# A change to a kernel

A Trainium2 kernel in raw Bass. Each change is traced through the code before it is run; then its result is given, and at the end why.

## The inputs

From the reference program:

~~~python
D_MODEL = 1024
BATCH = 1
SEQ = 1024
DEPTH = 1
CHUNK = 64
N_META = 16
D_MIX = D_MODEL
D_A = D_MIX // 2
HEAD_A = 64
H_A = D_A // HEAD_A
LORA_W = 64
LORA_A = 64
LORA_G = 128
DECAY_SCALE = math.exp(-0.5)
GN_EPS_A = 64e-5
D_B = D_MIX - D_A
H_B = 4
HEAD_B = D_B // H_B
ROPE_BASE = 10000.0
GN_EPS_B = 1e-5
P_A = 3 * D_A + LORA_W + LORA_A + LORA_G
P_B = 4 * D_B
P_IN = P_A + P_B
N_GROUPS = 4
EXPERTS_PER_GROUP = 8
N_EXPERTS = N_GROUPS * EXPERTS_PER_GROUP
TOP_K = 2
D_EXPERT = 512
MOE_BLOCK = 128
NORM_EPS = 1e-6
kernel_name = 'hybrid_rwkv7_retention_hmoe'
_drawn_inputs = setup_inputs
def setup_inputs(seed: int = 0) -> dict:
    key = jax.random.key(seed)
    ks = iter(jax.random.split(key, 32))
    f32 = jnp.float32
    nrm = lambda shape, scale: jax.random.normal(next(ks), shape, f32) * scale
    D = D_MODEL
    return {
        'x': nrm((BATCH, SEQ, D), 1.0),
        'meta_tokens': nrm((N_META, D), 1.0),
        'norm_mix': 1.0 + nrm((DEPTH, D), 0.02),
        'w_in': nrm((DEPTH, D, P_IN), D ** -0.5),
        'shift_mu': jax.random.uniform(next(ks), (DEPTH, P_A), f32, 0.1, 0.9),
        'decay_w0': jax.random.uniform(next(ks), (DEPTH, D_A), f32, -3.0, 3.0),
        'decay_up': nrm((DEPTH, LORA_W, D_A), 0.5 * LORA_W ** -0.5),
        'iclr_a0': nrm((DEPTH, D_A), 0.5),
        'iclr_up': nrm((DEPTH, LORA_A, D_A), 0.5 * LORA_A ** -0.5),
        'gate_up': nrm((DEPTH, LORA_G, D_A), LORA_G ** -0.5),
        'k_k': 0.85 + nrm((DEPTH, D_A), 0.05),
        'k_a': 1.0 + nrm((DEPTH, D_A), 0.05),
        'r_k': nrm((DEPTH, D_A), 0.1),
        'ln_w_a': 1.0 + nrm((DEPTH, D_A), 0.02),
        'ln_b_a': nrm((DEPTH, D_A), 0.02),
        'gn_w_b': 1.0 + nrm((DEPTH, D_B), 0.02),
        'w_out': nrm((DEPTH, D_MIX, D), D_MIX ** -0.5),
        'norm_ffn': 1.0 + nrm((DEPTH, D), 0.02),
        'router_group_w': nrm((DEPTH, D, N_GROUPS), D ** -0.5),
        'router_group_b': nrm((DEPTH, N_GROUPS), 0.01),
        'router_expert_w': nrm((DEPTH, D, N_EXPERTS), D ** -0.5),
        'router_expert_b': nrm((DEPTH, N_EXPERTS), 0.01),
        'moe_w_gate': nrm((DEPTH, N_EXPERTS, D, D_EXPERT), D ** -0.5),
        'moe_w_up': nrm((DEPTH, N_EXPERTS, D, D_EXPERT), D ** -0.5),
        'moe_w_down': nrm((DEPTH, N_EXPERTS, D_EXPERT, D), D_EXPERT ** -0.5),
        'norm_final': 1.0 + nrm((D,), 0.02),
    }
def setup_inputs(seed=0):
    import zlib
    import numpy as np
    out = dict(_drawn_inputs(seed))
    spreads = {}
    factors = {'k_k': 12.132,
     'ln_w_a': 11.381,
     'ln_b_a': 12.337,
     'gn_w_b': 9.553,
     'router_group_b': 19.445,
     'router_expert_b': 21.707,
     'norm_final': 7.85,
     'norm_ffn': 3.857}
    for name, (base, spread) in spreads.items():
        noise = np.random.default_rng([zlib.crc32(name.encode()), seed]).standard_normal(out[name].shape)
        drawn = base * np.exp(spread * noise) if base else spread * noise
        out[name] = __import__('jax').numpy.asarray(drawn.astype(out[name].dtype))
    for name, factor in factors.items():
        out[name] = (out[name] * factor).astype(out[name].dtype)
    return out
~~~

## The kernel

This version passes the check below. Parts that the changes do not touch are left out, as marked.

~~~python
from contextlib import ExitStack
import math
import numpy as np
import concourse.bass as bass
from concourse import mybir
F32, F32R, I32 = mybir.dt.float32, mybir.dt.float32r, mybir.dt.int32
ACT = mybir.ActivationFunctionType
ALU = mybir.AluOpType
X = mybir.AxisListType.X
P = 128
D = 1024
KD = D // P
# ... lines 13 to 23 left out
N_GROUPS, PER_GROUP, NE = 4, 8, 32
NR = N_GROUPS + NE
DE = 512
KE = DE // P
# ... lines 28 to 48 left out
def block_columns(kind, i):
    one = lambda at: np.arange(at, at + P)
# ... lines 51 to 53 left out
    return one({"r": 0, "k": DA, "v": 2 * DA, "w": 3 * DA, "g": 3 * DA + P, "rv": PA + 2 * DB, "rg": PA + 3 * DB}[kind] + i * P)
# ... lines 55 to 121 left out
def fills():
    order = []
    for q in range(5):
        if q > 0:
            order += [(name, q - 1, f) for name in ("g", "a", "bh", "kh", "v", "gate") for f in range(2)]
        if q < 4:
            order += [("rn", q, f) for f in range(2)]
    order += [("kd", p, a, f) for p in range(2) for a in range(2) for f in range(2)]
    order += [("rg", i, f) for i in range(4) for f in range(2)]
    order += [("rv", i, f) for i in range(4) for f in range(2)]
    return {name: i for i, name in enumerate(order)}
FILL = fills()
# ... lines 134 to 140 stand in the diff
    with ExitStack() as top:
        sems = {}
        def sem(name):
            if name not in sems:
                sems[name] = nc.alloc_semaphore(name=name)
            return sems[name]
        for name in KEPT:
            sem(name)
        def free_sems():
            names = [n for n in sems if n not in KEPT]
            nc.clear_and_free_semaphores([sems.pop(n) for n in names])
            nc.all_engine_barrier()
# ... lines 153 to 158 left out
        h2_dram = scr("h2_rows", (SEQ, D))
        u2_dram = scr("u2_rows", (SEQ, D))
        y_dram = scr("y_slots", (NBLK * P, D))
# ... lines 162 to 172 left out
        def two_names(stack, name, shape, dt, other, other_shape, other_dt=F32):
# ... lines 174 to 176 left out
            return first, nc.alloc_sbuf_tensor_at(other, other_shape, other_dt, offset=at)
        first_at, fm1, m_fm = project(nc, d, locals())
        free_sems()
        hot, e_max, r_of = tile(top, "hot", [P, 2, NTX, NE]), tile(top, "e_max", [P, 2, NTX]), tile(top, "r_of", [P, 2, NTX])
        slot_row, count = tile(top, "slot_row", [P, NBLK], I32), tile(top, "count", [P, NE])
        route_consts = tile(top, "route_consts", [P, NROUTE])
        def route_cst(name):
            a, b = ROUTE_AT[name]
            return route_consts[:, a:b]
        slots, weight = tile(top, "slots", [P, 2, NTX], I32), tile(top, "weight", [P, 2, NTX])
        extra = tile(top, "extra", [1, 1 + EXTRA], I32)
        gap = -nc.sbuf_base % 512
        if gap:
            tile(top, "up_to_the_line", [P, gap // 4])
# ... lines 191 to 196 stand in the diff
        first_x = [nc.alloc_sbuf_tensor_at(f"first_x{b}", [P, D], F32, offset=weights_at + 9 * MATRIX + b * 4 * D) for b in range(2)]
        x_hi, x_lo = (nc.alloc_sbuf_tensor_at(n, [P, KD, P], F32R, offset=weights_at + 9 * MATRIX + (2 + i) * 4 * D) for i, n in enumerate(("x_hi", "x_lo")))
        mix(nc, d, locals())
        free_sems()
        dispatch_and_experts(nc, d, out, locals())
ZEROS_FROM = 4
SOLVE_US = {("v", 3): 9.0, ("bonus", 3): 4.0, 16: 1.5}
for n_, first_, last_ in ((17, 9.0, 1.2), (18, 1.5, 1.0), (19, 9.0, 1.2), (20, 2.0, 1.0), (21, 9.0, 1.2), (22, 2.0, 1.0), (23, 8.0, 1.2),
                          (24, 8.0, 1.2), (25, 8.0, 1.2), (26, 8.0, 1.2), (27, 9.0, 2.0), (28, 12.0, 0.0), (29, 12.0, 0.0)):
    SOLVE_US[n_], SOLVE_US["low", n_] = first_, last_
def solve_steps():
    cost = lambda i: 2 * (i * (C - 1 - i) / 956 + 0.2)
# ... lines 209 to 224 left out
def project(nc, d, env):
    sem, tile, ps, ident, consts, half, cst = (env[k] for k in ("sem", "tile", "ps", "ident", "consts", "half", "cst"))
    two_names, fm_dram, tm_dram, tm_meta_dram, decay = (env[k] for k in ("two_names", "fm_dram", "tm_dram", "tm_meta_dram", "decay"))
    y_dram, gram_dram, inv_dram = env["y_dram"], env["gram_dram"], env["inv_dram"]
    with ExitStack() as s:
# ... lines 230 to 257 left out
        tri = nc.alloc_sbuf_tensor_at("triangles", [P, C, C], F32, offset=solve_at)
        assert C * C <= 4 * TOK
        early_terms, late_terms = e_neg[:, 0:D], ln_rows[:].rearrange("p i c -> p (i c)")
        gram = cum[:, 0:2 * NTX * C].rearrange("p (n c) -> p n c", c=C)
        fm1 = nc.alloc_sbuf_tensor_at("fm1", [P, FM_ALL, P], F32, offset=first_at)
        m_fm = nc.alloc_sbuf_tensor_at("m_fm", [P, 12, N_META], F32, offset=first_at + 4 * FM_ALL * P)
# ... lines 264 to 280 left out
        h_in = [tm[:, 0, :]] + [ap[:, 0:D] for ap in (k, tw, ta, cum, e_neg, kk, k2, b)]
        squares = [ap[:, 0:D] for ap in (k_d, b_d, k_h, r, v)]
# ... lines 283 to 309 left out
        with nc.Block() as block:
            @block.sync
            def _(sp):
# ... lines 313 to 345 left out
                sp.dma_start(consts[:, P:], d["consts"][:, P:]).then_inc(sem("consts_loaded"), 16)
# ... lines 347 to 351 left out
                for n in range(1, NB):
# ... lines 353 to 357 left out
                    if ZEROS_FROM <= n < ZEROS_FROM + EXTRA:
                        block_at = (NE + n - ZEROS_FROM) * P
                        sp.dma_start(y_dram[block_at:block_at + P, :].rearrange("p (a c) -> p a c", c=2 * P),
                                     zero[:].unsqueeze(1).to_broadcast([P, D // (2 * P), 2 * P])).then_inc(sem("zero_stored"), 16)
# ... lines 362 to 459 left out
            def _(act):
                def square(t):
                    w = N_META if t == 0 else P
                    act.wait_ge(sem(f"h_loaded{t}"), 16)
                    act.activation(squares[t % 5][0:w, :], h_in[t][0:w, :], ACT.Square, scale=D ** -0.5,
# ... lines 465 to 520 left out
                def exps(q):
                    act.wait_ge(sem("cum_ready"), q + 1)
                    act.activation(e_neg[:], cum[:], ACT.Exp, scale=0.5 * DECAY).then_inc(sem("e_neg_ready"), 1)
                    act.activation(e_x[:, :, 1:C + 1], by_chunk(cum), ACT.Exp, scale=-0.5 * DECAY).then_inc(sem("e_in_ready"), 1)
                    act.activation(e_m[:, 1:N_META + 1], cum[:, 0:N_META], ACT.Exp, scale=-0.5 * DECAY).then_inc(sem("e_in_ready"), 1)
# ... lines 526 to 735 left out
            def _(dve):
# ... lines 737 to 753 left out
                def low_rows(t):
# ... lines 755 to 757 left out
                    dve.tensor_tensor(four(u_lo[:, :, tile_cols(t)]), ps[:, b_:b_ + 2, 0:4 * w].rearrange("p a (k t) -> p a k t", k=4),
                                      four(u_hi[:, :, tile_cols(t)].bitcast(F32)), ALU.subtract).then_inc(sem("u_lo_ready"), 1)
                def low(n):
                    dve.wait_ge(sem("w_hi_ready"), n + 1)
                    dve.tensor_tensor(w_lo[n % 3][:], w_raw[n % 3][:], w_hi[n % 3][:].bitcast(F32), ALU.subtract
# ... lines 763 to 940 left out
                def rope(j):
# ... lines 942 to 960 left out
                    dve.tensor_tensor(o1[:, cols], o1[:, cols], t1[:, cols], ALU.subtract).then_inc(sem("rope_ready"), 1)
# ... lines 962 to 975 left out
                dve.wait_ge(sem("consts_loaded"), 16)
# ... lines 977 to 1045 left out
            def _(pe):
# ... lines 1047 to 1195 left out
                pe.wait_ge(sem("consts_loaded"), 16)
# ... lines 1197 to 1238 left out
                pe.wait_ge(sem("zr_done"), UNIT_NO[NB - 1, 2] + 1 - N_SH)
                turn_block(("rv", 3), rv[1])
                keep_busy(pe, ps, cst, 3, 3)
    return first_at, fm1, m_fm
LAST_HALF = 1
COUNT_BANK, ROWS_BANK = 2, 3
GATE_CUT, DOWN_CUT = 6, 3
def mix(nc, d, env):
    sem, tile, ps, ident, cst = (env[k] for k in ("sem", "tile", "ps", "ident", "cst"))
    fm_dram, tm_dram, tm_meta_dram, h2_dram, u2_dram, y_dram, half, logits, decay = (
        env[k] for k in ("fm_dram", "tm_dram", "tm_meta_dram", "h2_dram", "u2_dram", "y_dram", "half", "logits", "decay"))
    hot, e_max, r_of, slot_row, count, route_consts, route_cst = (
# ... lines 1251 to 1256 stand in the diff
        def sb(name, *shape, dt=F32):
            if nc.sbuf_base <= first_at < nc.sbuf_base + 4 * math.prod(shape):
                tile(s, "first_features", [P, (first_at - nc.sbuf_base) // 4 + FM_ALL * P + 12 * N_META])
            return tile(s, name, [P, *shape], dt)
        assert nc.sbuf_base == weights_at
        tm, m_tm = sb("tm", QM_ROW + 1, DA), sb("m_tm", len(TM_META), DA)
        inverse = sb("inverse", 2, DA)
        rb_t, ak_t = tm[:, RB_ROW, :], tm[:, QM_ROW, :]
        assert NTX % 2 == 0 and nc.sbuf_base == weights_at + 2 * 4 * KD * DE
        v_even, gate_bonus, rk_t = sb("v_even", DA), sb("gate_bonus", 2, DA), sb("rk_t", DA)
        w_hi = tile(s, "w_out_hi", [P, KD, D], F32R)
        w_lo, w_raw = env["two_names"](s, "w_out_lo", [P, KD, D], F32R, "w_out_raw", [P, KD, D])
        assert nc.sbuf_base <= first_at
        a_hi, a_lo, b_hi, b_lo = (sb(n, 4, P, dt=F32R) for n in ("a_hi", "a_lo", "b_hi", "b_lo"))
        assert nc.sbuf_base == weights_at + 7 * MATRIX
        router_w, logit_parts, add_parts = sb("router_w", KD, C), sb("logit_parts", P), sb("add_parts", NR)
        gain, router_b, ffn_gain = sb("norm_ffn_rows", D), sb("router_b", NR), sb("ffn_gain", KD)
        h_in, h2, u2, h2_t = sb("h_res", D), sb("h2", D), sb("u2", D), sb("h2_t", KD, P)
# ... lines 1275 to 1321 left out
        with nc.Block() as block:
            @block.sync
            def _(sp):
# ... lines 1325 to 1342 left out
                for name in ("m_fm_loaded", "fm_a_loaded", "fm_r_loaded1", "fm_q_loaded"):
                    sp.sem_inc(sem(name), 16)
# ... lines 1345 to 1382 left out
                sp.dma_start(w_raw[:, 0:4, :], w_rows[:, 0:4, :]).then_inc(sem("w_out_loaded0"), 16)
                load_tm(1, "gate", "bonus")
                sp.dma_start(gain[:], d["norm_ffn"].partition_broadcast(P)).then_inc(sem("router_loaded"), 16)
                sp.dma_start(ffn_gain[:], d["ffn_gain"]).then_inc(sem("router_loaded"), 16)
                sp.dma_start(router_b[:, 0:N_GROUPS], d["router_group_b"].partition_broadcast(P)).then_inc(sem("router_loaded"), 16)
                sp.dma_start(router_b[:, N_GROUPS:NR], d["router_expert_b"].partition_broadcast(P)).then_inc(sem("router_loaded"), 16)
                sp.dma_start(router_w[:, :, 0:N_GROUPS], d["router_group_w"].rearrange("(k p) n -> p k n", p=P)).then_inc(sem("router_loaded"), 16)
                sp.dma_start(router_w[:, :, N_GROUPS:NR], d["router_expert_w"].rearrange("(k p) n -> p k n", p=P)).then_inc(sem("router_loaded"), 16)
                sp.wait_ge(sem("m_copies_ready"), M_COPIES["state"])
                load_h(1)
                def first_weights(i, name):
                    for q in range(4):
# ... lines 1395 to 1402 stand in the diff
                        load_tm(t, "bh", "kh")
                        if t + 1 < NT:
                            load_heads(t + 1)
                            load_next(t + 1)
                            load_inv(t + 1)
                        sp.wait_ge(sem("mixed_a_ready"), n)
                        load_tm(t, "gate", "bonus")
                    if t + 1 < NT:
                        sp.wait_ge(sem("mixed_b_ready"), t)
                        load_tm(t + 1, "rg", "rg")
                        sp.wait_ge(sem("w_done"), t)
                        load_tm(t + 1, "a", "a")
                    if n:
                        store_h2(n)
                        load_h(t)
                        store_u2(n)
                    if t + 2 < NT:
                        load_retention(t + 2)
                    sp.wait_ge(sem("n_m_done"), t)
                sp.wait_ge(sem("mixed_b_ready"), NTX)
                first_weights(0, "moe_w_gate")
# ... lines 1424 to 1434 stand in the diff
                def rstd_a(n):
                    pool.wait_ge(sem("var_a"), n)
                    pool.tensor_tensor(stat[:, 2, :], stat[:, 1, :], half[:, 0:HA], ALU.pow).then_inc(sem("rstd_a"), 1)
                def rstd_b(t):
                    pool.wait_ge(sem("var_b"), t)
                    pool.tensor_tensor(stat[:, 5, 0:HB], stat[:, 6, 0:HB], half[:, 0:HB], ALU.pow).then_inc(sem("rstd_b"), 1)
                    pool.wait_ge(sem("rstd_b"), t)
                    pool.tensor_tensor(stat[:, 8, 0:HB], stat[:, 4, 0:HB], stat[:, 5, 0:HB], ALU.mult).then_inc(sem("offset_b"), 1)
                def rstd_h(n):
                    pool.wait_ge(sem("var_h"), n)
                    pool.tensor_tensor(stat[:, 7, 1:2], stat[:, 7, 0:1], half[:, 0:1], ALU.pow).then_inc(sem("rstd_h"), 1)
                rstd_b(1)
                for k in range(4):
                    pool.wait_ge(sem("w_out_hi_ready"), k + 5)
                    pool.tensor_tensor(w_lo[:, k, :], w_raw[:, k, :], w_hi[:, k, :].bitcast(F32), ALU.subtract).then_inc(sem("w_out_lo_ready_a"), 1)
# ... lines 1450 to 1462 left out
            def _(act):
# ... lines 1464 to 1472 left out
                def mean_square(n):
# ... lines 1474 to 1476 left out
                    act.activation(u2[:], h2[:], ACT.Square, scale=D ** -0.5, accum_out=stat[:, 7, 2:3]).then_inc(sem("h2_mean_square"), 1)
# ... lines 1478 to 1548 left out
                act.wait_ge(sem("consts_loaded"), 16)
                for t in range(1, NT):
                    body(t)
                def half_square(c):
                    cols = slice(c * 512, (c + 1) * 512)
                    act.wait_ge(sem("h2_ready"), 2 * NTX - 1 + c)
                    if c == 0:
                        act.wait_ge(sem("u2_stored"), 16 * (NTX - 1))
                    act.activation(u2[:, cols], h2[:, cols], ACT.Square, scale=D ** -0.5, accum_out=stat[:, 7, 2 + c:3 + c]).then_inc(sem("half_squared"), 1)
                mixed_rows_a(NTX)
                half_square(0)
                copy(h2_t[:, 0:4, :], ps[:, 6, :], "h2_turned0", NTX, "h2_t0_ready")
                half_square(1)
                copy(h2_t[:, 4:8, :], ps[:, 7, :], "h2_turned1", NTX, "h2_t1_ready")
                act.dma_start(h2_dram[(NTX - 1) * P:NTX * P, :], h2[:]).then_inc(sem("h2_stored"), 16)
                act.wait_ge(sem("h2_by_gain"), 2)
                act.wait_ge(sem("rstd_h"), NTX)
                act.wait_ge(sem("half_squared"), 2)
# ... lines 1567 to 1576 stand in the diff
                act.activation(first_up_hi[:], first_raw[1][:], ACT.Copy).then_inc(sem("up_hi_ready"), 1)
                act.wait_ge(sem("x_turned"), 1)
                act.activation(x_hi[:], ps[:, 4:6, :].rearrange("p a (k t) -> p (a k) t", t=P), ACT.Copy).then_inc(sem("x_hi_ready"), 1)
                act.wait_ge(sem("gate_hi_ready"), 1)
                act.wait_ge(sem("up_hi_ready"), 1)
                act.wait_ge(sem("x_hi_ready"), 1)
            @block.vector
            def _(dve):
                def tt(dst, a, b, op, done):
                    dve.tensor_tensor(dst, a, b, op).then_inc(sem(done), 1)
                def masked(dst, src, mask, after, t, done):
                    dve.wait_ge(sem(after), t)
# ... lines 1589 to 1618 left out
                def a_centre(n):
                    dve.wait_ge(sem("a_mean"), n)
                    tt(heads(y[:]), heads(y[:]), per_head(stat[:, 0, :]), ALU.subtract, "a_centred")
# ... lines 1622 to 1644 left out
                def low_a(n):
                    dve.wait_ge(sem("a_hi_ready"), n)
                    tt(a_lo[:].rearrange("p k t -> p (k t)"), ps[:, 2, :], a_hi[:].rearrange("p k t -> p (k t)").bitcast(F32), ALU.subtract, "a_lo_ready")
                def low_b(t, bank):
                    dve.wait_ge(sem("b_hi_ready"), t)
                    tt(b_lo[:].rearrange("p k t -> p (k t)"), ps[:, bank, :], b_hi[:].rearrange("p k t -> p (k t)").bitcast(F32), ALU.subtract, "b_lo_ready")
                def w_low(k):
                    dve.wait_ge(sem("w_out_hi_ready"), k - 3)
                    tt(w_lo[:, k, :], w_raw[:, k, :], w_hi[:, k, :].bitcast(F32), ALU.subtract, "w_out_lo_ready_b")
# ... lines 1654 to 1863 left out
                dve.wait_ge(sem("consts_loaded"), 16)
# ... lines 1865 to 1885 left out
                choose_group(NTX)
                choose_first(NTX)
                choose_second(NTX)
                rows(NTX - 1, ROWS_BANK)
                rows_in_slots(NTX)
                ranks(NTX, 0)
                own_slots(NTX)
                dve.wait_ge(sem("rows_done"), NTX)
                dve.tensor_tensor(slot_row[:, 0:NE], slot_sum[:], ps[:, ROWS_BANK, 128:128 + NE], ALU.add).then_inc(sem("slot_row_ready"), 1)
                dve.tensor_copy(count[:], ps[:, COUNT_BANK, 192:192 + NE]).then_inc(sem("slot_row_ready"), 1)
                dve.wait_ge(sem("slot_row_ready"), 2)
                dve.wait_ge(sem("gate_hi_ready"), 1)
# ... lines 1898 to 1907 stand in the diff
                def turn4(bank, src):
                    for j in range(4):
                        tr = pe.transpose(ps[:, bank, j * P:(j + 1) * P], src[:, j * P:(j + 1) * P], ident)
                    return tr
                def head(x_, p_, h):
                    return x_[p_, h, :] if len(x_.shape) == 3 else x_[p_, h * C:(h + 1) * C]
                def chunks(bank, pairs):
                    for h in range(HA):
                        for c in range(2):
                            p_ = slice(c * C, (c + 1) * C)
                            f = slice(h * C, (h + 1) * C)
                            for n, (lhs, rhs) in enumerate(pairs):
# ... lines 1920 to 2077 left out
                def turn_h2_1(n):
                    pe.wait_ge(sem("h2_ready"), 2 * n)
                    turn4(7, h2[:, 512:D]).then_inc(sem("h2_turned1"), 1)
# ... lines 2081 to 2277 left out
                pe.wait_ge(sem("consts_loaded"), 16)
# ... lines 2279 to 2299 left out
                pe.wait_ge(sem("x_rows_loaded0"), 16)
                for k_ in range(KD):
                    mm = pe.transpose(ps[:, 4 + k_ // 4, (k_ % 4) * P:(k_ % 4 + 1) * P], first_x[0][:, k_ * P:(k_ + 1) * P], ident)
                mm.then_inc(sem("x_turned"), 1)
                keep_busy(pe, ps, cst, 7, 3)
def dispatch_and_experts(nc, d, out, env):
    sem, tile, ps, ident = (env[k] for k in ("sem", "tile", "ps", "ident"))
    two_names, cst = env["two_names"], env["route_cst"]
    h2_dram, u2_dram, y_dram, half, logits = (env[k] for k in ("h2_dram", "u2_dram", "y_dram", "half", "logits"))
    hot, e_max, r_of, slot_row, count = (env[k] for k in ("hot", "e_max", "r_of", "slot_row", "count"))
    NTR = NT - 1
    with ExitStack() as outer:
        slots, weight, extra, rows_at = (env[k] for k in ("slots", "weight", "extra", "weights_at"))
        assert nc.sbuf_base == rows_at
        tile(outer, "first_gate_matrix", [P, KD, DE], F32R)
        gate_lo, up_lo = [env["first_gate_lo"]], [tile(outer, "up_lo0", [P, KD, DE], F32R)]
# ... lines 2316 to 2322 stand in the diff
        def one(view, e):
            return (view[e:e + 1] if isinstance(e, int) else view[bass.ds(e, 1)]).rearrange("a p k n -> p (a k) n")
        with ExitStack() as s:
            def sb(name, *shape):
                return tile(s, name, [P, *shape])
            h_at = -(-nc.sbuf_base // 32) * 32
            tile(s, "first_gate_high", [P, KD, DE], F32R)
            tile(s, "first_up_high", [P, KD, DE], F32R)
            gate_hi, up_hi = env["first_gate_hi"], env["first_up_hi"]
            down_hi = tile(s, "down_hi", [P, KE, D], F32R)
            assert NTR * D <= 2 * KD * DE and KE * D <= KD * DE
            h_in = nc.alloc_sbuf_tensor_at("h_last", [P, NTR, D], F32, offset=rows_at)
            lower_late = nc.alloc_sbuf_tensor_at("lower_late", [P, 4, D], F32, offset=rows_at + 2 * MATRIX)
            y_upper = nc.alloc_sbuf_tensor_at("y_upper", [P, NTR, D], F32, offset=h_at + 4 * KD * DE)
            down_hi_last = nc.alloc_sbuf_tensor_at("down_hi_last", [P, KE, D], F32R, offset=h_at)
            matrices = {"gate": (gate_raw, gate_lo, gate_hi, GATE_CUT), "up": (up_raw, up_lo, up_hi, GATE_CUT),
                        "down": (down_raw, down_lo, down_hi, DOWN_CUT)}
            assert h_at == rows_at + 6 * MATRIX and nc.sbuf_base == rows_at + 9 * MATRIX
            sb("first_rows", 4, D)
            x_rows, x_hi, x_lo = env["first_x"], env["x_hi"], env["x_lo"]
            hid_hi, hid_lo = (tile(s, n, [P, KE, P], F32R) for n in ("hid_hi", "hid_lo"))
            act_t, hid = sb("act_t", DE), sb("hid", DE)
            y_out = [sb(f"y_out{b}", D) for b in range(2)]
            more_row = tile(s, "more_row", [P, 1], I32)
            gain = sb("norm_final_rows", D)
# ... lines 2348 to 2360 left out
            g_max, g_exp, g_prob, e_gap, e_ratio = sb("g_max", NTR), sb("g_exp", NTR, N_GROUPS), sb("g_prob", NTR), sb("e_gap", NTR), sb("e_ratio", NTR)
# ... lines 2362 to 2368 left out
            is_slot, lower_first = two_names(s, "is_slot", [P, 2 * NTR, P], F32, "lower_first", [P, 2, D])
# ... lines 2370 to 2381 left out
                with eng.If(total > 0):
                    if begin:
                        begin()
                    with eng.Fori(1, total + 1) as n:
                        body(n)
                    if end:
                        end()
            def is_first(e):
                return isinstance(e, int) and e == 0
            with nc.Block() as block:
                @block.sync
                def _(sp):
# ... lines 2394 to 2401 stand in the diff
                        sp.wait_ge(sem("gate_done"), e - 1)
                        sp.dma_start(gate_raw[b][:], one(wg_v, e)).then_inc(sem(f"w_gate_loaded{b}"), 16)
                        sp.wait_ge(sem("up_done"), e - 1)
                        sp.dma_start(up_raw[b][:], one(wu_v, e)).then_inc(sem(f"w_up_loaded{b}"), 16)
                    def down(e, b):
                        sp.wait_ge(sem("down_done"), e - 1)
                        sp.dma_start(down_raw[b][:], one(wd_v, e)).then_inc(sem(f"w_down_loaded{b}"), 16)
                    gate_up(2, 0)
                    gate_up(3, 1)
                    down(2, 0)
                    with sp.Fori(2, NE // 2) as i:
                        gate_up(2 * i, 0)
# ... lines 2414 to 2417 left out
                    def more(n):
# ... lines 2419 to 2421 left out
                        sp.dma_start(gate_raw[0][:], one(wg_v, e)).then_inc(sem("more_w_loaded"), 16)
                        sp.dma_start(up_raw[0][:], one(wu_v, e)).then_inc(sem("more_w_loaded"), 16)
                        sp.dma_start(down_raw[0][:], one(wd_v, e)).then_inc(sem("more_w_loaded"), 16)
# ... lines 2425 to 2436 left out
                    sp.sem_inc(sem("more_over"), 1)
# ... lines 2438 to 2442 left out
                def _(pool):
# ... lines 2444 to 2448 left out
                    def low(name, e):
                        raw, lo, hi, cut = matrices[name]
                        pool.wait_ge(sem(f"{name}_hi_ready"), e + 1)
                        pool.tensor_tensor(lo[e % 2][:, cut:, :], raw[e % 2][:, cut:, :], hi[:, cut:, :].bitcast(F32),
                                           ALU.subtract).then_inc(sem(f"{name}_lo2_ready"), 1)
# ... lines 2454 to 2463 left out
                    def more(n):
                        pool.wait_ge(sem("x_rows_loaded1"), 16 * NE // 2)
# ... lines 2466 to 2501 left out
                def _(act):
# ... lines 2503 to 2514 left out
                    def turned_hid(e):
                        act.wait_ge(sem("hid_turned"), e + 1)
                        act.activation(x_hi[:, 0:KE, :] if isinstance(e, int) and e == NE - 1 else hid_hi[:], ps[:, 2, :].rearrange("p (k t) -> p k t", t=P), ACT.Copy
                                       ).then_inc(sem("hid_hi_ready"), 1)
                    def finish(e, b, n):
                        act.wait_ge(sem("down_done"), e + 1)
                        if not (isinstance(e, int) and e < 2):
# ... lines 2522 to 2525 left out
                    def body(e, b, n, first, last):
                        if not (isinstance(e, int) and e < 2):
                            finish(e - 2, b, n - 1)
                        if not first:
                            act.wait_ge(sem(f"w_down_loaded{1 - b}"), 16 * (n + b))
                            high("down", e - 1, 1 - b)
                        gated(e)
                        if not first:
                            turned_hid(e - 1)
                        if not last:
                            act.wait_ge(sem(f"w_gate_loaded{1 - b}"), 16 * (n + b + 1))
                            high("gate", e + 1, 1 - b)
# ... lines 2538 to 2547 stand in the diff
                    turned_hid(NE - 1)
                    finish(NE - 2, 0, NE // 2 - 1)
                    act.wait_ge(sem("y_stored1"), 16 * (NE // 2 - 1))
                    for c in range(2):
                        cols = slice(c * 512, (c + 1) * 512)
                        act.wait_ge(sem("down_done" if c else "last_half_done"), NE if c else 1)
                        act.activation(y_out[1][:, cols], ps[:, c, :], ACT.Copy).then_inc(sem("y_evacuated" if c else "last_half_out"), 1)
                        act.wait_ge(sem("y_evacuated" if c else "last_half_out"), NE if c else 1)
                        act.dma_start(y_dram[(NE - 1) * P:NE * P, cols], y_out[1][:, cols]).then_inc(sem("y_stored1"), 16)
                    act.wait_ge(sem("y_stored0"), 16 * NE // 2)
                    def more(n):
                        e = n + (NE - 1)
# ... lines 2560 to 2572 left out
                    for t in range(NTR):
                        rows_added(act, t)
                        act.activation(y_lower[t], added(t), ACT.Square, scale=D ** -0.5, accum_out=rms[:, 0, t:t + 1]
# ... lines 2576 to 2579 left out
                def _(dve):
                    def low(name, e, b, whole=False):
# ... lines 2582 to 2584 left out
                        dve.tensor_tensor(lo[b][:, :cut, :], raw[b][:, :cut, :], hi[:, :cut, :].bitcast(F32),
                                          ALU.subtract).then_inc(sem(f"{name}_lo_ready"), 1)
                    def turned_x(e):
                        dve.wait_ge(sem("x_hi_ready"), e + 1)
                        dve.tensor_tensor(x_lo[:], ps[:, 4:6, :].rearrange("p a (k t) -> p (a k) t", t=P), x_hi[:].bitcast(F32),
                                          ALU.subtract).then_inc(sem("x_lo_ready"), 1)
                    def turned_hid(e):
                        dve.wait_ge(sem("hid_hi_ready"), e + 1)
                        hi, lo = (x_hi[:, 0:KE, :], x_lo[:, 0:KE, :]) if isinstance(e, int) and e == NE - 1 else (hid_hi[:], hid_lo[:])
                        dve.tensor_tensor(lo, ps[:, 2, :].rearrange("p (k t) -> p k t", t=P), hi.bitcast(F32), ALU.subtract).then_inc(sem("hid_lo_ready"), 1)
# ... lines 2595 to 2613 left out
                    def last_low(part, done):
                        ks = slice(part * KE // 2, (part + 1) * KE // 2)
                        dve.wait_ge(sem("down_hi_ready"), NE)
                        dve.tensor_tensor(down_lo[1][:, ks, :], down_raw[1][:, ks, :], down_hi_last[:, ks, :].bitcast(F32),
                                          ALU.subtract).then_inc(sem(done), 1)
# ... lines 2619 to 2631 left out
                    def weights_begun():
                        gl = logits[:, :, 0:N_GROUPS]
                        red(g_max[:], gl, ALU.max)
                        dve.tensor_tensor(g_exp[:], gl, over_last(g_max[:], N_GROUPS), ALU.subtract).then_inc(sem("g_exp_in"), 1)
                        dve.tensor_tensor(e_gap[:], e_max[:, 1], e_max[:, 0], ALU.subtract).then_inc(sem("e_gap_ready"), 1)
                    def weights():
                        dve.wait_ge(sem("g_exp_ready"), 1)
                        red(g_prob[:], g_exp[:])
                        dve.wait_ge(sem("e_ratio_ready"), 1)
                        step(dve.tensor_scalar(e_gap[:], e_ratio[:], 1.0, None, ALU.add, ALU.bypass))
                        tt(g_prob[:], g_prob[:], e_gap[:], ALU.mult)
                        step(dve.reciprocal(weight[:, 0], g_prob[:]))
                        tt(weight[:, 1], weight[:, 0], e_ratio[:], ALU.mult)
                    def count_blocks():
# ... lines 2646 to 2648 left out
                        tt(more_start[:], more_end[:], more_blocks[:], ALU.subtract)
# ... lines 2650 to 2652 left out
                    def extra_list():
# ... lines 2654 to 2657 left out
                        tt(base_gap[:], base_gap[:], cst("slot_base"), ALU.subtract)
# ... lines 2659 to 2678 left out
                    def extra_entries():
                        entry = lambda ap: ap.rearrange("p j t -> p (j t)")
                        tt(full[:], over_last(entry(r_of[:]), 8), every(cst("thresholds"), 2 * NTR), ALU.is_ge)
                        red(in_slot[:], full[:])
                        step(dve.scalar_tensor_tensor(in_slot[:], in_slot[:], float(-P), entry(r_of[:]), ALU.mult, ALU.add))
                        tt(from_block[:], over_last(entry(slot_f[:]), EXTRA + 1), every(cst("block_at"), 2 * NTR), ALU.is_ge)
                        tt(in_extra[:], from_block[:, :, 0:EXTRA], from_block[:, :, 1:EXTRA + 1], ALU.subtract)
                        for j in range(2):
                            of_j = in_extra[:, j * NTR:(j + 1) * NTR, :]
                            tt(of_j, of_j, over_last(cst("row_no"), EXTRA), ALU.mult)
                        dve.tensor_tensor(is_slot[:], over_last(in_slot[:], P), every(cst("slot_no"), 2 * NTR), ALU.is_equal
                                          ).then_inc(sem("extra_entries_ready"), 1)
                    def extra_rows():
                        extra_entries()
# ... lines 2693 to 2703 stand in the diff
                            count_blocks()
                        if e == 6:
                            block_owners()
                        if e == 8:
                            extra_list()
                        for j in range(2):
                            if e == 10 + 4 * j:
                                slots_of(j)
                            if e == 12 + 4 * j:
                                slots_past(j)
                        if e == 18:
                            lower_weights()
# ... lines 2716 to 2763 left out
                def _(pe):
# ... lines 2765 to 2779 left out
                    def gate(e, b, whole=False):
# ... lines 2781 to 2787 left out
                        product(0, x_hi, x_lo, gate_hi, gate_lo[b], KD, rest=rest).then_inc(sem("gate_done"), 1)
# ... lines 2789 to 2795 left out
                    def turn_hid(e):
                        pe.wait_ge(sem("hid_ready"), e + 1)
                        for k in range(KE):
                            mm = pe.transpose(ps[:, 2, k * P:(k + 1) * P], hid[:, k * P:(k + 1) * P], ident)
                        mm.then_inc(sem("hid_turned"), 1)
                    def last_down(e, b):
                        for name in ("hid_hi", "hid_lo", "down_hi", "down_lo"):
                            pe.wait_ge(sem(f"{name}_ready"), e + 1)
                        rest = (KE // 2, lambda: pe.wait_ge(sem("last_lo_ready"), 1))
                        product(0, x_hi, x_lo, down_hi_last, down_lo[b], KE, slice(0, 512), rest).then_inc(sem("last_half_done"), 1)
                        product(1, x_hi, x_lo, down_hi_last, down_lo[b], KE, slice(512, D)).then_inc(sem("down_done"), 1)
                    def down(e, b, between=None, whole=False):
# ... lines 2808 to 2812 left out
                            pe.wait_ge(sem("y_evacuated"), e)
                        rest = None if whole else (DOWN_CUT, lambda: pe.wait_ge(sem("down_lo2_ready"), e + 1))
                        product(6, hid_hi, hid_lo, down_hi, down_lo[b], KE, slice(0, 512), rest)
                        if between:
                            between()
                        product(7, hid_hi, hid_lo, down_hi, down_lo[b], KE, slice(512, D)).then_inc(sem("down_done"), 1)
                    def extra_rows():
                        pe.wait_ge(sem("extra_entries_ready"), 1)
                        for i in range(2 * NTR):
                            mm = pe.matmul(ps[:, 3, 0:EXTRA], is_slot[:, i, :], in_extra[:, i, :], start=(i == 0), stop=(i == 2 * NTR - 1))
                        mm.then_inc(sem("extra_rows_done"), 1)
                    def first_gate():
                        for k in range(KD):
# ... lines 2826 to 2832 stand in the diff
                    def body(e, b, n, first, last):
                        if first:
                            first_gate()
                        else:
                            gate(e, b)
                        if not first:
                            turn_hid(e - 1)
                        up(e, b)
                        if not last:
                            pe.wait_ge(sem(f"x_rows_loaded{1 - b}"), 16 * (n + 1 + b))
                            turn_x(e + 1, 1 - b)
                        if not first:
# ... lines 2845 to 2870 left out
_NAMES = ['x', 'meta_tokens', 'norm_mix', 'w_in', 'shift_mu', 'decay_w0', 'decay_up', 'iclr_a0', 'iclr_up', 'gate_up',
          'k_k', 'k_a', 'r_k', 'ln_w_a', 'ln_b_a', 'gn_w_b', 'w_out', 'norm_ffn', 'router_group_w', 'router_group_b',
          'router_expert_w', 'router_expert_b', 'moe_w_gate', 'moe_w_up', 'moe_w_down', 'norm_final']
def kernel(**inputs):
# ... lines 2875 to 2883 left out
    for name in _NAMES:
# ... lines 2885 to 2895 left out
        if name in ("moe_w_gate", "moe_w_up", "moe_w_down"):
# ... lines 2897 to 2901 left out
    out = nc.dram_tensor("out_rows", (SEQ, D), F32, kind="ExternalOutput").ap()
    layer(nc, data, out)
    r = run_bass_kernel_spmd(nc, [{"in_" + n: a for n, a in arrays.items()}], core_ids=[0])
    return r.results[0]["out_rows"].reshape(1, SEQ, D)
~~~

## The check

Each version is built for the chip and then run in the instruction-level simulator with its race detector on. The run must end, and the outputs must be finite and agree with the reference within bounds. A version can fail by a data race, a semaphore race, a deadlock, NaN or inf, wrong values, a read of memory that it has not written, or a refusal by the build. The simulator fills memory that was never written with NaN and refuses most reads of bytes that still belong to an earlier tile.

## Change 1, to the kernel above

~~~diff
--- before.py
+++ after.py
@@ -134,7 +134,7 @@
 META_TURNS = [(name, q) for q in range(4) for name in ("bh", "kh", "v")]
 META_TURNS += [("kd", p, a) for p in range(2) for a in range(2)] + [("rv", i) for i in range(4)]
 META_NO = {name: i for i, name in enumerate(META_TURNS)}
-KEPT = ("consts_loaded", "x_rows_loaded0", "x_rows_loaded1", "w_gate_loaded1",
+KEPT = ("consts_loaded", "x_rows_loaded0", "x_rows_loaded1", "w_gate_loaded1", "w_down_loaded0", "w_up_loaded1",
         "tm_rv_stored", "inv_stored", "meta_stored0", "meta_stored1", "meta_stored2", "x_turned", "x_hi_ready", "x_lo_ready", "gate_hi_ready", "up_hi_ready")
 MATRIX = 4 * KD * DE
 def layer(nc, d, out):
@@ -191,6 +191,7 @@
         weights_at = nc.sbuf_base
         first_raw = [nc.alloc_sbuf_tensor_at(f"{n}_raw0", [P, KD, DE], F32, offset=weights_at + i * MATRIX) for i, n in enumerate(("gate", "up"))]
         second_raw = [nc.alloc_sbuf_tensor_at(f"second_{n}_raw", [P, KD, DE], F32, offset=weights_at + (2 + i) * MATRIX) for i, n in enumerate(("gate", "up"))]
+        first_down_raw = nc.alloc_sbuf_tensor_at("first_down_raw", [P, KE, D], F32, offset=weights_at + 4 * MATRIX)
         first_gate_lo = nc.alloc_sbuf_tensor_at("first_gate_lo", [P, KD, DE], F32R, offset=weights_at)
         first_gate_hi = nc.alloc_sbuf_tensor_at("first_gate_hi", [P, KD, DE], F32R, offset=weights_at + 6 * MATRIX)
         first_up_hi = nc.alloc_sbuf_tensor_at("first_up_hi", [P, KD, DE], F32R, offset=weights_at + 7 * MATRIX)
@@ -1251,6 +1252,7 @@
         env[k] for k in ("hot", "e_max", "r_of", "slot_row", "count", "route_consts", "route_cst"))
     weights_at, first_raw, first_at, fm1, m_fm = (env[k] for k in ("weights_at", "first_raw", "first_at", "fm1", "m_fm"))
     second_raw, first_gate_lo, first_gate_hi, first_x = (env[k] for k in ("second_raw", "first_gate_lo", "first_gate_hi", "first_x"))
+    first_down_raw = env["first_down_raw"]
     first_up_hi, x_hi, x_lo, inv_dram = (env[k] for k in ("first_up_hi", "x_hi", "x_lo", "inv_dram"))
     BIG = 1e30
     with ExitStack() as s:
@@ -1395,8 +1397,15 @@
                         k = slice(q * KD // 4, (q + 1) * KD // 4)
                         if i == 0 and q == 3:
                             sp.wait_ge(sem("y0_done"), NTX)
-                        sp.dma_start(first_raw[i][:, k, :], d[name][0][:, k, :]).then_inc(sem("first_weights_loaded"), 16)
-                        sp.wait_ge(sem("first_weights_loaded"), 16 * (4 * i + q + 1))
+                        j = 4 * i + q
+                        if j >= 2:
+                            sp.wait_ge(sem(f"first_weights_loaded{j % 2}"), 16 * (j // 2))
+                        sp.dma_start(first_raw[i][:, k, :], d[name][0][:, k, :]).then_inc(sem(f"first_weights_loaded{j % 2}"), 16)
+                def second_gate():
+                    for q in range(4):
+                        k = slice(q * KD // 4, (q + 1) * KD // 4)
+                        sp.dma_start(second_raw[0][:, k, :], d["moe_w_gate"][1][:, k, :]).then_inc(sem("second_gate_loaded"), 16)
+                        sp.wait_ge(sem("second_gate_loaded"), 16 * (q + 1))
                 for t in range(1, NT):
                     n = t - 1
                     if n:
@@ -1424,11 +1433,14 @@
                 first_weights(1, "moe_w_up")
                 sp.wait_ge(sem("proj1_done"), NTX)
                 sp.wait_ge(sem("proj0_done"), NTX)
+                second_gate()
+                sp.sem_inc(sem("w_gate_loaded1"), 16)
                 sp.wait_ge(sem("h2_stored"), 16 * NTX)
                 sp.wait_ge(sem("u2_stored"), 16 * NTX)
                 sp.wait_ge(sem("x_rows_loaded0"), 16)
+                sp.dma_start(first_down_raw[:], d["moe_w_down"][0]).then_inc(sem("w_down_loaded0"), 16)
+                sp.dma_start(second_raw[1][:], d["moe_w_up"][1]).then_inc(sem("w_up_loaded1"), 16)
                 sp.wait_ge(sem("x_rows_loaded1"), 16)
-                sp.dma_start(second_raw[0][:], d["moe_w_gate"][1]).then_inc(sem("w_gate_loaded1"), 16)
                 sp.wait_ge(sem("route_consts_loaded"), 16)
             @block.gpsimd
             def _(pool):
@@ -1567,10 +1579,12 @@
                 act.activation(u2[:], h_in[:], ACT.Copy, scale=stat[:, 7, 1:2]).then_inc(sem("u2_ready"), 1)
                 act.wait_ge(sem("u2_ready"), NTX)
                 act.dma_start(u2_dram[(NTX - 1) * P:NTX * P, :], u2[:]).then_inc(sem("u2_stored"), 16)
-                act.wait_ge(sem("first_weights_loaded"), 16 * 4)
+                for b in range(2):
+                    act.wait_ge(sem(f"first_weights_loaded{b}"), 16 * 2)
                 act.wait_ge(sem("proj1_done"), NTX)
                 act.activation(first_gate_hi[:], first_raw[0][:], ACT.Copy).then_inc(sem("gate_hi_ready"), 1)
-                act.wait_ge(sem("first_weights_loaded"), 16 * 8)
+                for b in range(2):
+                    act.wait_ge(sem(f"first_weights_loaded{b}"), 16 * 4)
                 act.wait_ge(sem("logits_ready"), NTX)
                 act.wait_ge(sem("h2_stored"), 16 * NTX)
                 act.wait_ge(sem("u2_stored"), 16 * NTX)
@@ -1898,10 +1912,12 @@
                 dve.wait_ge(sem("gathers_made"), 1)
                 dve.tensor_tensor(first_gate_lo[:, 0:KD // 2, :], first_raw[0][:, 0:KD // 2, :], first_gate_hi[:, 0:KD // 2, :].bitcast(F32),
                                   ALU.subtract).then_inc(sem("gate_lo_half_ready"), 1)
+                dve.tensor_tensor(first_gate_lo[:, KD // 2:6, :], first_raw[0][:, KD // 2:6, :], first_gate_hi[:, KD // 2:6, :].bitcast(F32),
+                                  ALU.subtract).then_inc(sem("gate_lo_half_ready"), 1)
                 dve.wait_ge(sem("x_hi_ready"), 1)
                 dve.tensor_tensor(x_lo[:], ps[:, 4:6, :].rearrange("p a (k t) -> p (a k) t", t=P), x_hi[:].bitcast(F32), ALU.subtract
                                   ).then_inc(sem("x_lo_ready"), 1)
-                dve.wait_ge(sem("gate_lo_half_ready"), 1)
+                dve.wait_ge(sem("gate_lo_half_ready"), 2)
                 dve.wait_ge(sem("x_lo_ready"), 1)
             @block.tensor
             def _(pe):
@@ -2316,7 +2332,9 @@
         gate_lo.append(tile(outer, "gate_lo1", [P, KD, DE], F32R))
         up_lo.append(tile(outer, "up_lo1", [P, KD, DE], F32R))
         gate_raw, up_raw = ([env["first_raw"][i], env["second_raw"][i]] for i in range(2))
+        first_down_raw = env["first_down_raw"]
         down_lo, down_raw = zip(*(two_names(outer, f"down_lo{b}", [P, KE, D], F32R, f"down_raw{b}", [P, KE, D]) for b in range(2)))
+        down_raw = (first_down_raw, down_raw[1])
         wg_v = d["moe_w_gate"]
         wu_v = d["moe_w_up"]
         wd_v = d["moe_w_down"]
@@ -2394,8 +2412,6 @@
                     sp.sem_inc(sem("w_gate_loaded0"), 16)
                     sp.sem_inc(sem("w_up_loaded0"), 16)
                     sp.sem_inc(sem("gate_lo2_ready"), 1)
-                    sp.dma_start(down_raw[0][:], one(wd_v, 0)).then_inc(sem("w_down_loaded0"), 16)
-                    sp.dma_start(up_raw[1][:], one(wu_v, 1)).then_inc(sem("w_up_loaded1"), 16)
                     sp.dma_start(down_raw[1][:], one(wd_v, 1)).then_inc(sem("w_down_loaded1"), 16)
                     sp.dma_start(gain[:], d["norm_final"].partition_broadcast(P)).then_inc(sem("last_gain_loaded"), 16)
                     def gate_up(e, b):
@@ -2538,10 +2554,13 @@
                             turned_x(e + 1)
                             act.wait_ge(sem(f"w_up_loaded{1 - b}"), 16 * (n + b + 1))
                             high("up", e + 1, 1 - b)
-                    act.wait_ge(sem("g_exp_in"), 1)
-                    act.activation(g_exp[:], g_exp[:], ACT.Exp).then_inc(sem("g_exp_ready"), 1)
-                    act.wait_ge(sem("e_gap_ready"), 1)
-                    act.activation(e_ratio[:], e_gap[:], ACT.Exp).then_inc(sem("e_ratio_ready"), 1)
+                        if isinstance(e, int) and e == 1:
+                            weight_exps()
+                    def weight_exps():
+                        act.wait_ge(sem("g_exp_in"), 1)
+                        act.activation(g_exp[:], g_exp[:], ACT.Exp).then_inc(sem("g_exp_ready"), 1)
+                        act.wait_ge(sem("e_gap_ready"), 1)
+                        act.activation(e_ratio[:], e_gap[:], ACT.Exp).then_inc(sem("e_ratio_ready"), 1)
                     run_pairs(act, body, NE)
                     act.wait_ge(sem("w_down_loaded1"), 16 * (NE // 2))
                     act.activation(down_hi_last[:], down_raw[1][:], ACT.Copy).then_inc(sem("down_hi_ready"), 1)
@@ -2693,11 +2712,12 @@
                         dve.wait_ge(sem("extra_rows_done"), 1)
                         dve.tensor_copy(slot_row[:, NE:NBLK], ps[:, 3, 0:EXTRA]).then_inc(sem("extra_rows_ready"), 1)
                         dve.wait_ge(sem("extra_rows_ready"), 1)
-                    dve.tensor_tensor(gate_lo[0][:, KD // 2:, :], gate_raw[0][:, KD // 2:, :], gate_hi[:, KD // 2:, :].bitcast(F32),
+                    dve.tensor_tensor(gate_lo[0][:, 6:, :], gate_raw[0][:, 6:, :], gate_hi[:, 6:, :].bitcast(F32),
                                       ALU.subtract).then_inc(sem("gate_lo_ready"), 1)
-                    weights_begun()
                     for e in range(NE):
                         body(e, e % 2, e // 2, e == 0, e == NE - 1)
+                        if e == 0:
+                            weights_begun()
                         if e == 2:
                             weights()
                         if e == 4:
@@ -2826,7 +2846,7 @@
                             pe.matmul(ps[:, 0, :], x_hi[:, k, :], gate_hi[:, k, :], start=(k == 0), stop=False)
                             pe.matmul(ps[:, 0, :], x_lo[:, k, :], gate_hi[:, k, :], start=False, stop=False)
                         for k in range(KD):
-                            if k == KD // 2:
+                            if k == 6:
                                 pe.wait_ge(sem("gate_lo_ready"), 1)
                             mm = pe.matmul(ps[:, 0, :], x_hi[:, k, :], gate_lo[0][:, k, :], start=False, stop=(k == KD - 1))
                         mm.then_inc(sem("gate_done"), 1)
~~~

### Trace

1. The hunks in order.
   - `KEPT` gains `w_down_loaded0` and `w_up_loaded1`.
   - `layer` adds `first_down_raw`, [P, KE, D] F32, at `weights_at + 4 * MATRIX`. `mix` fetches it from `env`.
   - `first_weights` splits its semaphore into `first_weights_loaded0/1`. `second_gate()` loads `second_raw[0]` in four parts on `second_gate_loaded`.
   - The `mix` sync tail runs `second_gate()` before the `h2_stored` wait, then `sem_inc(w_gate_loaded1, 16)`. It also loads `first_down_raw` and `second_raw[1]` before the `x_rows_loaded1` wait.
   - The scalar queue waits on both new semaphores, at 32 and then 64.
   - The vector queue in `mix` adds a subtract of k 4:6, and `gate_lo_half_ready` is awaited at 2.
   - The dispatch makes `down_raw[0]` the early tensor and drops two DMAs.
   - The two Exp activations move to the end of body 1 on the scalar queue, and `weights_begun()` moves behind body 0 on the vector queue.
   - The last gate-low piece becomes k 6:8, and PE waits for it at k == 6.

2. Addresses. MATRIX = 4*8*512 = 16384 bytes per partition, written M. In `mix` the first assert on `weights_at + 2 * 4 * KD * DE` puts `v_even` at 2M. `v_even`, `gate_bonus` and `rk_t` take 2048 + 4096 + 2048 = 8192 bytes, to 2.5M. `w_out_hi` takes 32768 bytes, to 4.5M, and `w_out_lo`/`w_out_raw` run to 6.5M. Four 2048-byte tiles reach 7M, which agrees with the second assert. So `second_raw[0]` (2M..3M) covers the three small tiles and the start of `w_hi`. `second_raw[1]` (3M..4M) covers `w_hi`. `first_down_raw` (4M..5M) covers the end of `w_hi` and the start of `w_lo`.

3. Does an early DMA overwrite `w_hi` or `w_lo` while PE still reads them? Sync keeps `wait_ge(sem("proj1_done"), NTX)` and the `proj0_done` wait before `second_gate()`, and all three new loads follow in program order. The matmul semaphores fire on completion. Closed.

4. Did the waits now behind `second_gate()` protect 2M..3M? `h2_stored` and `u2_stored` cover DMAs out of `h2` and `u2`, which are allocated above 7M. `x_rows_loaded0/1` cover gathers into `first_x` at 9M. By their names `v_even`, `gate_bonus` and `rk_t` feed the mixed rows that the last projection multiplies, so their reads come before proj. The individual readers are in left-out lines. No printed routing buffer lies in 2M..5M; lines 1275 to 1321 are left out and are not guessed at.

5. The split semaphore, run by hand. j=0 and j=1 issue at once. j=2 waits sem0 >= 16 and j=3 waits sem1 >= 16. j=4 waits sem0 >= 32, j=5 waits sem1 >= 32, and j=6 and j=7 wait for 48. Can one semaphore carry two DMAs in flight, the hazard the Trainium skill describes under why a DMA increments by 16? No. Before each issue the same-parity predecessor has reached its full count. The scalar wait `16 * 2` on both means j=0..3, the whole gate matrix, and `16 * 4` means all eight parts. The `y0_done` wait still precedes q == 3. Earlier issue of q=1 and q=2 removes no compute ordering, because the old wait was only on a DMA. Sync no longer waits for j=6 and j=7, but the scalar queue waits for 64 on each before the block ends, so the clear in `free_sems` has a waiter ahead of it.

6. `w_gate_loaded1` now gets 16 from `sem_inc`. Does it say more than has landed? `second_gate` ends with `wait_ge(second_gate_loaded, 64)`, one DMA at a time, and the increment follows. The skill's DMA rules say a DMA semaphore must be dedicated and be 0 at first DMA use. Here the first DMA on it is `gate_up(3, 1)`, when it holds 16. That rule needs a concrete effect: the waiter for expert 3 needs 32, the earlier 16 is fixed and complete, and the DMA adds exactly 16. A partial count cannot reach 32. `sem_inc(w_gate_loaded0, 16)` followed by `gate_up(2, 0)` has the same arithmetic. Closed for the check.

7. `w_down_loaded0` and `w_up_loaded1` may still be climbing when `mix` ends. `free_sems` frees only `n not in KEPT`, and both are kept, so no clear touches them. In the dispatch, scalar body (e=1, b=1, n=0) waits `w_down_loaded0` at 16*(0+1) = 16. Body (e=0, b=0, n=0) waits `w_up_loaded1` at 16. Each has exactly one DMA by then. The next on each are `down(2, 0)`, after `down_done` >= 1, and `gate_up(3, 1)`, after `up_done` >= 2. Both follow consumption of the first load. With the two old DMAs removed no count is doubled.

8. Do the names match in the dispatch? `outer` stacks gate 0 at 0, `up_lo0` at 1M, `gate_lo1` at 2M, `up_lo1` at 3M, down 0 at 4M and down 1 at 5M. The assert `h_at == rows_at + 6 * MATRIX` confirms it. `first_down_raw` at 4M is the place of `down_lo[0]`, as `down_raw0` was. KE*D*4 = 16384 = M. `matrices` is built after `down_raw` is reassigned. The source `d["moe_w_down"][0]` is [P, KE, D], equal to `one(wd_v, 0)`, and `d["moe_w_up"][1]` equals `one(wu_v, 1)`. The early contents are not overwritten: nothing printed writes 3M..5M at dispatch start.

9. Gate low parts of expert 0. `mix` writes k 0:4 and 4:6 of `first_gate_lo` exactly over `first_raw[0]`, with disjoint slices. Both inputs are in SBUF and start at partition 0, legal for Vector fp32 `tensor_tensor`. The `gate_hi_ready` wait precedes them, and the scalar queue passed both load waits before writing `gate_hi`. Vector waits for count 2 before it ends. The dispatch writes `6:`, and PE uses k 0..5 first and waits `gate_lo_ready` at k == 6. The pieces 4 + 2 + 2 = 8 cover all k, with no gap and no double subtraction. That matters because a second subtraction in place would spoil the values.

10. The moved exponentials. Can the scalar queue and the vector queue wait on each other? Scalar reaches `weight_exps()` after its whole body 1 and needs `g_exp_in`, which Vector gives after its body 0. Vector body 0 could need scalar results of body 0 or body 1, such as `gate_hi` for expert 1, and all of those are issued before `weight_exps`. Vector asks for `g_exp_ready` only after body 2. Could its body 2 need scalar body 3 while scalar is held? Scalar is held only until Vector's body 0 is over, so there is no cycle. Most of the vector body is left out.

11. Is e a Python int at 1 on the scalar queue? `run_pairs` is left out, but `isinstance(e, int) and e < 2` guards `finish`, and the sync loop `Fori(2, NE // 2)` starts at expert 4, so 0 and 1 are unrolled. `weight_exps` is defined before `run_pairs(act, body, NE)` calls `body`, so the closure resolves. The call is emitted once. `weights_begun` reads `logits` and `e_max`, which no printed line rewrites in body 0.

12. Space and semaphores. No tile is added, only an address inside an existing range. At most four more semaphore names live together in `mix`. The skill gives 256 per core, and the total cannot be formed from the printed lines.

13. Weighing. No fault was found in the printed lines. The riskiest new access is the early write to 2M..5M in `mix`; it is closed by the `proj1_done`/`proj0_done` waits at NTX, with a small remainder in left-out buffers. Next is the in-place split of gate low, closed by the slices 0:4, 4:6 and 6:8. The forecast is that the version passes.

Verdict before the run: it passes the check (chance of passing: 84 in 100).

### Result

The version passed the check. It also gave the right result on a Trainium2 chip.

## Why change 1 passed

A near version failed with a semaphore race:

~~~text
SemaphoreRace: SP (I-5386) waits for semaphore $153 first_weights_loaded >= 16, which can be met by SP (I-5383) (incremented it to 16) and also by SP (I-5384) (incremented it to 32): on hardware the wait may pass after either.
~~~

From that version to this one:

~~~diff
--- before.py
+++ after.py
@@ -1398,7 +1398,8 @@
                         if i == 0 and q == 3:
                             sp.wait_ge(sem("y0_done"), NTX)
-                        sp.dma_start(first_raw[i][:, k, :], d[name][0][:, k, :]).then_inc(sem("first_weights_loaded"), 16)
-                        if 4 * i + q >= 1:
-                            sp.wait_ge(sem("first_weights_loaded"), 16 * (4 * i + q))
+                        j = 4 * i + q
+                        if j >= 2:
+                            sp.wait_ge(sem(f"first_weights_loaded{j % 2}"), 16 * (j // 2))
+                        sp.dma_start(first_raw[i][:, k, :], d[name][0][:, k, :]).then_inc(sem(f"first_weights_loaded{j % 2}"), 16)
                 def second_gate():
                     for q in range(4):
@@ -1579,8 +1580,10 @@
                 act.wait_ge(sem("u2_ready"), NTX)
                 act.dma_start(u2_dram[(NTX - 1) * P:NTX * P, :], u2[:]).then_inc(sem("u2_stored"), 16)
-                act.wait_ge(sem("first_weights_loaded"), 16 * 4)
+                for b in range(2):
+                    act.wait_ge(sem(f"first_weights_loaded{b}"), 16 * 2)
                 act.wait_ge(sem("proj1_done"), NTX)
                 act.activation(first_gate_hi[:], first_raw[0][:], ACT.Copy).then_inc(sem("gate_hi_ready"), 1)
-                act.wait_ge(sem("first_weights_loaded"), 16 * 8)
+                for b in range(2):
+                    act.wait_ge(sem(f"first_weights_loaded{b}"), 16 * 4)
                 act.wait_ge(sem("logits_ready"), NTX)
                 act.wait_ge(sem("h2_stored"), 16 * NTX)
~~~

The easiest place to break was `first_weights`, which now keeps two loads in flight. The near version put both on one semaphore: it issued the loads of j=0 and j=1 and then ran `sp.wait_ge(sem("first_weights_loaded"), 16 * (4 * i + q))` with value 16. The message says that the wait for 16 "can be met by" I-5383, which raised the count to 16, and also by I-5384, which raised it to 32. Those are, likely, the loads of j=0 and j=1. The Trainium skill, in its DMA page on why a DMA increments by 16, states the rule: with two DMAs in flight on one semaphore, parts of the later one can fill the count for the earlier, so each in-flight slot needs its own.

Here `sem(f"first_weights_loaded{j % 2}")` gives even and odd loads separate semaphores. Before load j, `sp.wait_ge(sem(f"first_weights_loaded{j % 2}"), 16 * (j // 2))` asks for 16, 32 and 48 on each parity, so one load at most is open per semaphore. The scalar queue waits for 32 on both before it reads the gate matrix, four loads, and for 64 on both before the up matrix, eight.

The early loads over 2M..5M stay behind `sp.wait_ge(sem("proj1_done"), NTX)` and the `proj0_done` wait.

The trace in hindsight. The forecast was right. Step 5 decided it: it ran both parities, found one open load on each, and named the hazard that the near version met. Step 4 inferred from names that `v_even`, `gate_bonus` and `rk_t` are read before the last projection, and left lines 1275 to 1321 open; step 10 rested on a left-out vector body, step 11 partly on the left-out `run_pairs`, and step 12 could not total the semaphores. The pass settles in the simulator that no race, deadlock or refusal arose there, and the chip run gave the right result.

To carry over. When a load loop is changed from one DMA in flight to two, check at every wait that each increment which the wait does not count is ordered after the wait or after the increments that it counts, and that each consumer waits, itself or behind another queue's wait, for the full count of the loads that it reads on each of the semaphores that those loads use.
